# A change to a kernel

A Trainium2 kernel in Tile for eight cores. Each change is traced through the code before it is run; then its result is given, and at the end why.

## The inputs

From the reference program:

~~~python
D_MODEL = 1024
BATCH = 1
SEQ = 1024
DEPTH = 1
PLE_DIM = 256
N_DIFF_HEADS = 8
DIFF_HEAD_DIM = 64
DIFF_V_DIM = 2 * DIFF_HEAD_DIM
N_RET_HEADS = 4
RET_KEY_DIM = 128
RET_VAL_DIM = 2 * RET_KEY_DIM
D_FF = 4 * D_MODEL
Q_BLOCK = 128
RET_CHUNK = 128
EPS = 1e-6
DIFF_QK_W = N_DIFF_HEADS * 2 * DIFF_HEAD_DIM
DIFF_V_W = N_DIFF_HEADS * DIFF_V_DIM
RET_QK_W = N_RET_HEADS * RET_KEY_DIM
RET_V_W = N_RET_HEADS * RET_VAL_DIM
IN_SPLITS = (DIFF_QK_W, DIFF_QK_W, DIFF_V_W,
             RET_QK_W, RET_QK_W, RET_V_W, RET_V_W,
             D_MODEL, D_MODEL)
D_IN = sum(IN_SPLITS)
kernel_name = "hybrid_diffattn_retention_gated_block"
_drawn_inputs = setup_float32
def setup_float32(seed: int = 0) -> dict:
    key = jax.random.key(0)
    ks = jax.random.split(key, 24)
    f32 = jnp.float32
    nrm = lambda k, shape, s: (jax.random.normal(k, shape, f32) * s)
    gain = lambda k, shape: 1.0 + 0.02 * jax.random.normal(k, shape, f32)
    L = DEPTH
    return {
        "x": nrm(ks[0], (BATCH, SEQ, D_MODEL), 1.0),
        "p": nrm(ks[1], (DEPTH, BATCH, SEQ, PLE_DIM), 1.0),
        "g_mix": gain(ks[2], (L, D_MODEL)),
        "w_in": nrm(ks[3], (L, D_MODEL, D_IN), D_MODEL ** -0.5),
        "lam_q1": nrm(ks[4], (L, DIFF_HEAD_DIM), 0.1),
        "lam_k1": nrm(ks[5], (L, DIFF_HEAD_DIM), 0.1),
        "lam_q2": nrm(ks[6], (L, DIFF_HEAD_DIM), 0.1),
        "lam_k2": nrm(ks[7], (L, DIFF_HEAD_DIM), 0.1),
        "g_diff_sub": gain(ks[8], (L, DIFF_V_DIM)),
        "g_ret_sub": gain(ks[9], (L, N_RET_HEADS, RET_VAL_DIM)),
        "w_branch_diff": nrm(ks[10], (L, DIFF_V_W, D_MODEL), DIFF_V_W ** -0.5),
        "w_branch_ret": nrm(ks[11], (L, RET_V_W, D_MODEL), RET_V_W ** -0.5),
        "w_out": nrm(ks[12], (L, D_MODEL, D_MODEL), D_MODEL ** -0.5),
        "g_mlp": gain(ks[13], (L, D_MODEL)),
        "w_ff1": nrm(ks[14], (L, D_MODEL, D_FF), D_MODEL ** -0.5),
        "w_ff2": nrm(ks[15], (L, D_FF, D_MODEL), D_FF ** -0.5),
        "g_ple": gain(ks[16], (L, D_MODEL)),
        "w_ple_gate": nrm(ks[17], (L, D_MODEL, D_MODEL), D_MODEL ** -0.5),
        "w_ple": nrm(ks[18], (L, PLE_DIM, D_MODEL), PLE_DIM ** -0.5),
        "g_final": gain(ks[19], (D_MODEL,)),
    }
def setup_float32(seed=0):
    import zlib
    import numpy as np
    out = dict(_drawn_inputs(seed))
    spreads = {}
    factors = {'g_mix': 2.93,
     'lam_k1': 4.391,
     'lam_q2': 4.605,
     'g_diff_sub': 178.721,
     'g_ret_sub': 75.953,
     'g_mlp': 10.022,
     'g_ple': 200.0,
     'g_final': 22.994,
     'p': 8.0,
     'w_ple_gate': 8.0,
     'w_ple': 8.0}
    for name, (base, spread) in spreads.items():
        noise = np.random.default_rng([zlib.crc32(name.encode()), seed]).standard_normal(out[name].shape)
        drawn = base * np.exp(spread * noise) if base else spread * noise
        out[name] = __import__('jax').numpy.asarray(drawn.astype(out[name].dtype))
    for name, factor in factors.items():
        out[name] = (out[name] * factor).astype(out[name].dtype)
    return out
def setup_inputs():
    return {k: jnp.asarray(v).astype(jnp.bfloat16) for k, v in setup_float32(0).items()}
~~~

## The kernel

This version passes the check below.

~~~python
import numpy as np
from contextlib import ExitStack
import concourse.bass as bass
import concourse.tile as tile
from concourse import mybir
from concourse.libnrt import PhysicalAddress, get_dma_mask_from_physical, logical_to_physical_core_id
F32 = mybir.dt.float32
F16 = mybir.dt.float16
BF16 = mybir.dt.bfloat16
ACT = mybir.ActivationFunctionType
ALU = mybir.AluOpType
GROUPS = [list(range(8))]
EPS = 1e-6
P = 128
NT = 8
def input_shard_spec():
    return {}
def _tables():
    f = np.float64
    ident = np.eye(P, dtype=np.float16)
    q = np.arange(P)[:, None].astype(f)
    u = np.arange(1024)[None, :].astype(f)
    bias = np.zeros((8, P, 1024), np.float16)
    for h in range(8):
        slope = 2.0 ** (-(h + 1))
        dist = q + 896 - u
        bias[h] = np.where(dist >= 0, -slope * dist, -60000.0).astype(np.float16)
    m = np.arange(P).astype(f)
    dm = np.zeros((8, P, P), np.float16)
    cst = np.zeros((8, P, 2), np.float32)
    qd = np.zeros((8, P, P), np.float32)
    for c in range(8):
        g = np.log(1.0 - 2.0 ** (-5.0 - (c // 2)))
        dm[c] = np.where(m[None, :] >= m[:, None], np.exp(-g * (m[:, None] + 1)), 0.0)
        cst[c, :, 0] = np.exp(g * (P - 1 - m))
        cst[c, :, 1] = np.exp(g * P)
        qd[c] = 128 ** -0.5 if c % 2 else np.exp(g * (m + 1))[None, :]
    return ident, bias, dm, cst, qd
def kernel(tc, ins, outs):
    nc = tc.nc
    out = outs[0]
    ident_np, bias_np, dm_np, cst_np, qd_np = _tables()
    ident_d = nc.inline_tensor(ident_np, name="ident_tab")
    bias_d = nc.inline_tensor(bias_np, name="bias_tab")
    dm_d = nc.inline_tensor(dm_np, name="dm_tab")
    cst_d = nc.inline_tensor(cst_np, name="cst_tab")
    qd_d = nc.inline_tensor(qd_np, name="qd_tab")
    pid = nc.sync.partition_id()
    w_in = ins["w_in"]
    with ExitStack() as st:
        const = st.enter_context(tc.sbuf_pool(name="const", bufs=1))
        ring = st.enter_context(tc.sbuf_pool(name="ring", bufs=13))
        small = st.enter_context(tc.sbuf_pool(name="small", bufs=4))
        attn_stack = ExitStack()
        attn = attn_stack.enter_context(tc.sbuf_pool(name="attn", bufs=1))
        ps_stack = ExitStack()
        sps = ps_stack.enter_context(tc.psum_pool(name="sps", bufs=2))
        mm = ps_stack.enter_context(tc.psum_pool(name="mm", bufs=2))
        at = ps_stack.enter_context(tc.psum_pool(name="at", bufs=1))
        def slot(shape, dt=BF16):
            return ring.tile(shape, dt, name="w", tag="w")
        issued = []
        def weights(out, in_):
            if len(issued) > 2:
                nc.sync.value_load(issued[-3][0:1, 0, 0:2].bitcast(mybir.dt.int32))
            nc.sync.dma_start(out=out, in_=in_)
            issued.append(out)
        def load_cols(src):
            r = []
            for j in range(src.shape[1] // 512):
                t = slot([P, NT, 512])
                for k in (0, 4):
                    weights(out=t[:, k:k + 4, :], in_=src[k * P:(k + 4) * P, j * 512:(j + 1) * 512]
                                      .rearrange("(k p) c -> p k c", p=P))
                r.append(t)
            return r
        def w_sec(dst, off):
            nc.sync.dma_start(
                out=dst, in_=w_in[0, :, bass.ds(off, P)].rearrange("(k p) c -> p k c", p=P)
            )
        head = pid // 2
        ident = const.tile([P, P], F16, name="ident")
        xs = [slot([P, 4, 1024]) for _ in range(2)]
        def load_x(t):
            nc.sync.dma_start(out=xs[t // 4][:, t % 4, :], in_=ins["x"][0, t * P:(t + 1) * P, :])
        load_x(0)
        load_x(1)
        nc.sync.dma_start(out=ident[:], in_=ident_d[:, :])
        load_x(2)
        load_x(3)
        gmix = const.tile([8, P], BF16, name="gmix")
        nc.sync.dma_start(out=gmix[:], in_=ins["g_mix"][0, :].rearrange("(k p) -> k p", p=P))
        wq = slot([P, NT, 384])
        w_sec(wq[:, :, 0:128], pid * 128)
        w_sec(wq[:, :, 128:256], pid * 128 + 1024)
        for t in range(4, 8):
            load_x(t)
        w_sec(wq[:, :, 256:384], pid * 128 + 2048)
        biasT = attn.tile([P, 1024], F16, name="biasT")
        nc.sync.dma_start(out=biasT[:], in_=bias_d[bass.ds(pid, 1), :, :].rearrange("o p f -> p (o f)"))
        lamt = const.tile([P, 4, 64], BF16, name="lamt")
        for j, n in enumerate(("lam_q1", "lam_k1", "lam_q2", "lam_k2")):
            nc.sync.dma_start(out=lamt[:, j, :], in_=ins[n][0, :].partition_broadcast(P))
        wr = slot([P, NT, 128])
        w_sec(wr[:], head * 128 + (pid - head * 2) * 512 + 3072)
        qd = attn.tile([P, P], F32, name="qd")
        nc.sync.dma_start(out=qd[:], in_=qd_d[bass.ds(pid, 1), :, :].rearrange("o p f -> p (o f)"))
        wv = slot([P, NT, 256])
        w_sec(wv[:, :, 0:128], pid * 128 + 4096)
        w_sec(wv[:, :, 128:256], pid * 128 + 5120)
        dmT = attn.tile([P, P], F16, name="dmT")
        nc.sync.dma_start(out=dmT[:], in_=dm_d[bass.ds(pid, 1), :, :].rearrange("o p f -> p (o f)"))
        cst = const.tile([P, 2], F32, name="cst")
        nc.sync.dma_start(out=cst[:], in_=cst_d[bass.ds(pid, 1), :, :].rearrange("o p f -> p (o f)"))
        kdec, cdec = cst[:, 0:1], cst[:, 1:2]
        grow = const.tile([24, P], BF16, name="grow")
        for j, n in enumerate(("g_mlp", "g_ple", "g_final")):
            src = ins[n][:] if n == "g_final" else ins[n][0, :]
            nc.sync.dma_start(out=grow[j * 8:(j + 1) * 8, :], in_=src.rearrange("(k p) -> k p", p=P))
        gcol = const.tile([P, 2], BF16, name="gcol")
        nc.sync.dma_start(
            out=gcol[:, 1:2],
            in_=ins["g_ret_sub"].rearrange("l h v -> (l h v)")[bass.ds(pid * 128, 128)].rearrange("(p o) -> p o", o=1),
        )
        nc.sync.dma_start(out=gcol[:, 0:1], in_=ins["g_diff_sub"][0, :].rearrange("(p o) -> p o", o=1))
        hT = ring.tile([P, 2, NT, 512], F16, name="hT", tag="hT", bufs=1)
        misc = slot([P, 4, 1024])
        xown, pown = misc[:, 2, :], misc[:, 3, 0:256]
        nc.sync.dma_start(out=xown, in_=ins["x"][0, bass.ds(pid * 128, 128), :])
        nc.sync.dma_start(out=pown, in_=ins["p"][0, 0, bass.ds(pid * 128, 128), :])
        wga = load_cols(w_in[0, :, 6144:7168])
        wgr = load_cols(w_in[0, :, 7168:8192])
        wpl = misc[:, 0:2, :]
        nc.sync.dma_start(out=wpl, in_=ins["w_ple"][0, :, :].rearrange("(k p) c -> p k c", p=P))
        wbd = load_cols(ins["w_branch_diff"][0, :, :])
        wbr = load_cols(ins["w_branch_ret"][0, :, :])
        wo = load_cols(ins["w_out"][0, :, :])
        wf1 = load_cols(ins["w_ff1"][0, :, :])
        wf2 = {}
        for b, fh in ((0, 0), (1, 0), (0, 1), (1, 1), (2, 0), (2, 1), (3, 0), (3, 1)):
            t = wf2[b, fh] = slot([P, 16, 256])
            for k in (0, 8):
                r0 = fh * 2048 + k * P
                weights(out=t[:, k:k + 8, :], in_=ins["w_ff2"][0, r0:r0 + 1024, b * 256:(b + 1) * 256]
                                  .rearrange("(k p) c -> p k c", p=P))
        wpg = load_cols(ins["w_ple_gate"][0, :, :])
        nc.scalar.preload_act_table_set("natural_log_exp_and_others")
        G_MLP, G_PLE, G_RET, X3 = 1.0 / 16, 1.0 / 256, 1.0 / 4096, 1.0 / 16
        eps = const.tile([P, 4], F32, name="eps")
        for j, v in enumerate((EPS, EPS * G_MLP ** 2, EPS * G_PLE ** 2, EPS * G_RET ** 2)):
            nc.vector.memset(eps[:, j:j + 1], v)
        mhalf = const.tile([P, 1], F32, name="mhalf")
        nc.vector.memset(mhalf[:], -0.5)
        ones = const.tile([P, P], BF16, name="ones")
        nc.vector.memset(ones[:], 1.0)
        identb = const.tile([P, P], BF16, name="identb")
        nc.vector.tensor_copy(identb[:], ident[:])
        warm = attn.tile([P, 512], BF16, name="warm", tag="gr", bufs=1)
        nc.vector.memset(warm[:], 0.0)
        wps = mm.tile([P, 512], F32, name="wps", tag="mm")
        for _ in range(16):
            nc.tensor.matmul(wps[:], warm[:, 0:128], warm[:], start=True, stop=True)
        gc32 = const.tile([P, 2], F32, name="gc32")
        lprod = const.tile([P, 2, 64], F32, name="lprod")
        lsum = const.tile([P, 2], F32, name="lsum")
        lexp = const.tile([P, 2], F32, name="lexp")
        neglam = const.tile([P, 1], F32, name="neglam")
        gT = const.tile([P, 4, NT], F32, name="gT")
        def rsqrt(r):
            nc.gpsimd.tensor_tensor(r, r, mhalf[:], ALU.pow)
        def rstd_wide(r, ss, n, j=0):
            nc.scalar.activation(r, ss, ACT.Ln, scale=(1.0, G_MLP ** 2, (G_PLE / X3) ** 2, G_RET ** 2)[j] / n, bias=eps[:, j:j + 1])
            return nc.scalar.activation(r, r, ACT.Exp, scale=-0.5)
        qz = attn.tile([P, 2, 1024], F16, name="qz")
        nc.gpsimd.memset(qz[64:128, 0, :], 0.0)
        nc.gpsimd.memset(qz[0:64, 1, :], 0.0)
        kT = attn.tile([P, 1024], F16, name="kT")
        vv = attn.tile([P, NT, P], F16, name="vv")
        qkr = attn.tile([P, 2, 1024], F16, name="qkr")
        qrT, krT = qkr[:, 0, :], qkr[:, 1, :]
        vr = attn.tile([P, NT, P], F16, name="vr")
        def mean_sq(xt, on_dve):
            sq = attn.tile([P, 1024], BF16, name="sq", tag="pe", bufs=4)
            ss = small.tile([P, 1], F32, name="ss")
            if on_dve:
                nc.vector.tensor_tensor_reduce(out=sq[:], in0=xt, in1=xt, scale=1.0 / 1024, scalar=0.0,
                                               op0=ALU.mult, op1=ALU.add, accum_out=ss[:])
            else:
                nc.scalar.activation(sq[:], xt, ACT.Square, scale=1.0 / 32, accum_out=ss[:])
            r = small.tile([P, 1], F32, name="r")
            nc.gpsimd.tensor_scalar(r[:], ss[:], EPS, None, ALU.add)
            rsqrt(r[:])
            return r
        def h_pairs():
            h2 = [attn.tile([P, 2, 1024], F16, name="h", tag="lg", bufs=3) for _ in range(2)]
            return [h2[t // 2][:, t % 2, :] for t in range(4)]
        def scaled(h, c, t, r):
            nc.vector.tensor_scalar(h, xs[c][:, t, :], r[:], None, ALU.mult)
        def gains(src, j0, n):
            pg = at.tile([P, 32], BF16, name="pg", tag="pa")
            nc.tensor.transpose(pg[:, 0:n * 8], src[:], identb[0:n * 8, 0:n * 8])
            nc.vector.tensor_copy(gT[:, j0:j0 + n, :], pg[:, 0:n * 8].rearrange("p (j k) -> p j k", k=NT))
        def turned(c, hs):
            for k2 in range(4):
                pool, tag = ((mm, "mm"), (at, ("pa", "po")[k2 // 2]))[k2 % 2]
                pt = pool.tile([P, 2, 512], F16, name="pt", tag=tag)
                for k in range(2):
                    for t in range(4):
                        nc.tensor.transpose(pt[:, k, t * P:(t + 1) * P],
                                            hs[t][:, (k2 * 2 + k) * P:(k2 * 2 + k + 1) * P], ident[:])
                for k in range(2):
                    kk = k2 * 2 + k
                    if k2 % 2 == 0 or kk == 7:
                        nc.vector.tensor_scalar(hT[:, c, kk, :], pt[:, k, :], gT[:, 0, kk:kk + 1], None, ALU.mult)
                    else:
                        nc.scalar.activation(hT[:, c, kk, :], pt[:, k, :], ACT.Copy, scale=gT[:, 0, kk:kk + 1])
        def projT(w, j, c):
            ps = mm.tile([P, 512], F32, name="ps", tag="mm")
            for k in range(NT):
                nc.tensor.matmul(ps[:], w[:, k, j * P:(j + 1) * P], hT[:, c, k, :],
                                 start=(k == 0), stop=(k == NT - 1))
            return ps
        def proj_q(c):
            cs = slice(c * 512, (c + 1) * 512)
            ps = projT(wq, 0, c)
            nc.scalar.activation(qz[0:64, 0, cs], ps[0:64, :], ACT.Copy, scale=0.125)
            nc.vector.tensor_scalar(qz[64:128, 1, cs], ps[64:128, :], 0.125, None, ALU.mult)
        def proj_k(c):
            ps = projT(wq, 1, c)
            nc.scalar.copy(kT[:, c * 512:(c + 1) * 512], ps[:])
        def proj_v(c):
            ps = mm.tile([P, 4, P], F32, name="ps", tag="mm")
            for t in range(4):
                for k in range(NT):
                    nc.tensor.matmul(ps[:, t, :], hT[:, c, k, t * P:(t + 1) * P], wq[:, k, 256:384],
                                     start=(k == 0), stop=(k == NT - 1))
            nc.vector.tensor_copy(vv[:, c * 4:c * 4 + 4, :], ps[:])
        yaT = attn.tile([P, NT, P], F16, name="yaT")
        def att_scores(i):
            n = (i + 1) * P
            l2 = small.tile([P, 2], F32, name="l2")
            pexp = []
            for c in range(2):
                lg = attn.tile([P, 1024], F32, name="lg", tag="lg", bufs=3)
                last = 3.0e38
                for n0 in range(0, n, 512):
                    n1 = min(n, n0 + 512)
                    sc = sps.tile([P, 512], F32, name="sc", tag="sc")
                    nc.tensor.matmul(sc[:, :n1 - n0], qz[:, c, i * P:(i + 1) * P], kT[:, n0:n1], start=True, stop=True)
                    mx = small.tile([P, 1], F32, name="mx", bufs=6)
                    nc.vector.tensor_tensor_reduce(
                        out=lg[:, n0:n1], in0=sc[:, :n1 - n0], in1=biasT[:, 1024 - n + n0:1024 - n + n1], scale=-1.0,
                        scalar=last, op0=ALU.add, op1=ALU.min, accum_out=mx[:])
                    last = mx[:]
                pe = attn.tile([P, 1024], F16, name="pe", tag="pe", bufs=4)
                nc.scalar.activation(pe[:, :n], lg[:, :n], ACT.Exp, scale=-1.0, bias=mx[:], accum_out=l2[:, c:c + 1])
                pexp.append(pe)
            return pexp, l2
        def att_out(i, pexp, l2):
            n = (i + 1) * P
            rec = small.tile([P, 2], F32, name="rec")
            nc.vector.reciprocal(rec[:], l2[:])
            p0, p1 = pexp
            dg = attn.tile([P, 2, P], F16, name="dg", tag="dg", bufs=2)
            nc.vector.tensor_scalar(dg[:, 0, :], ident[:], rec[:, 0:1], None, ALU.mult)
            nc.vector.tensor_scalar(dg[:, 1, :], ident[:], rec[:, 1:2], neglam[:], ALU.mult, ALU.mult)
            aT = attn.tile([P, NT, P], F16, name="aT", tag="aT", bufs=2)
            for k0 in range(0, i + 1, 4):
                k1 = min(k0 + 4, i + 1)
                pool, tag = ((at, "pa"), (mm, "rt"))[k0 // 4]
                pa = pool.tile([P, 4, P], F32, name="pa", tag=tag)
                for k in range(k0, k1):
                    for c, pe in enumerate((p0, p1)):
                        nc.tensor.matmul(pa[:, k - k0, :], pe[:, k * P:(k + 1) * P], dg[:, c, :], start=(c == 0), stop=(c == 1))
                nc.scalar.copy(aT[:, k0:k1, :], pa[:, 0:k1 - k0, :])
            po = at.tile([P, 2, P], F32, name="po", tag="po")
            for k in range(i + 1):
                nc.tensor.matmul(po[:, 0, :], vv[:, k, :], aT[:, k, :], start=(k == 0), stop=(k == i))
            sq2 = attn.tile([P, P], BF16, name="sq2", tag="sq2", bufs=2)
            nc.scalar.activation(sq2[:], po[:, 0, :], ACT.Square)
            nc.tensor.matmul(po[:, 1, :], ones[:], sq2[:], start=True, stop=True)
            rb = attn.tile([P, P], F32, name="rb", tag="rb", bufs=2)
            rstd_wide(rb[:], po[:, 1, :], 128)
            nc.vector.scalar_tensor_tensor(yaT[:, i, :], po[:, 0, :], gc32[:, 0:1], rb[:], ALU.mult, ALU.mult)
        pend = []
        def attention(i):
            if i < NT:
                pend.append((i, *att_scores(i)))
            if i == NT or len(pend) > 1:
                att_out(*pend.pop(0))
        msg = attn.tile([P, NT, 128], F32, name="msg")
        yrT, ssr = msg[:, :, 0:64].bitcast(F16), msg[:, :, 64:128].bitcast(BF16)
        R = attn.tile([P, NT, P], F32, name="R")
        def sigmoid(ps):
            e = attn.tile([P, 512], F32, name="e", tag="e", bufs=2)
            nc.scalar.activation(e[:], ps, ACT.Exp, scale=-1.0)
            nc.vector.tensor_scalar(e[:], e[:], 1.0e30, 1.0, ALU.min, ALU.add)
            nc.scalar.activation(e[:], e[:], ACT.Ln)
            return e
        def proj_ret(c):
            cs = slice(c * 512, (c + 1) * 512)
            ps = mm.tile([P, 4, P], F32, name="ps", tag="mm")
            for t in range(4):
                for k in range(NT):
                    nc.tensor.matmul(ps[:, t, :], hT[:, c, k, t * P:(t + 1) * P], wv[:, k, 0:128],
                                     start=(k == 0), stop=(k == NT - 1))
            nc.scalar.copy(vr[:, c * 4:c * 4 + 4, :], ps[:])
            ps = projT(wv, 1, c)
            gr = attn.tile([P, 512], F16, name="gr", tag="gr", bufs=1)
            nc.vector.tensor_scalar(gr[:], ps[:], gc32[:, 1:2], None, ALU.mult)
            e = sigmoid(ps[:])
            nc.scalar.activation(e[:], e[:], ACT.Exp, scale=-1.0)
            nc.vector.tensor_tensor(sil[:, cs], gr[:], e[:], ALU.mult)
        def proj_qk():
            mine = attn.tile([P, 1024], F16, name="mine", tag="mine", bufs=1)
            peer = attn.tile([P, 1024], F16, name="peer", tag="peer", bufs=1)
            for c in range(2):
                ps = projT(wr, 0, c)
                nc.vector.tensor_tensor(mine[:, c * 512:(c + 1) * 512].rearrange("p (j r) -> p j r", j=4),
                                        ps[:].rearrange("p (j r) -> p j r", j=4),
                                        qd[:].unsqueeze(1).broadcast_to([P, 4, P]), ALU.mult)
            with tc.collective(replica_groups=GROUPS, shared_outs=[peer[:]], sems=1, stream="pair") as cc:
                for arm in tc.SwitchCoreId([mybir.EngineType.Pool], n=256):
                    rank = arm.logical % 8
                    me, to = (logical_to_physical_core_id(arm.logical - rank + q, arm.node_id_4, trn_type="TRN2")
                              for q in (rank, rank ^ 1))
                    addr = PhysicalAddress.from_phys(to, node_id=arm.node_id_4)
                    cc.remote_dma(peer[:], mine[:], remote_sem=cc.sems[0], pid=addr.pnc, routing_id=addr.rid,
                                  dma_engine_mask=get_dma_mask_from_physical(me, to))
                    cc.wait_inc(cc.sems[0], bin(get_dma_mask_from_physical(to, me)).count("1"), acquire=[peer[:]])
            me = nc.gpsimd.partition_id()
            nc.gpsimd.tensor_copy(qkr[:, bass.ds(me % 2, 1), :], mine[:].unsqueeze(1))
            nc.gpsimd.tensor_copy(qkr[:, bass.ds(1 - me % 2, 1), :], peer[:].unsqueeze(1))
        def retention(c):
            ps = mm.tile([P, 4, P], F32, name="ps", tag="rt")
            pk = mm.tile([P, 4, P], F16, name="pk", tag="rt")
            for j in range(4):
                cs = slice((c * 4 + j) * P, (c * 4 + j + 1) * P)
                nc.tensor.matmul(ps[:, j, :], krT[:, cs], qrT[:, cs], start=True, stop=True)
            for j in range(4):
                cs = slice((c * 4 + j) * P, (c * 4 + j + 1) * P)
                nc.tensor.transpose(pk[:, j, :], krT[:, cs], ident[:])
            s16 = attn.tile([P, 4, P], F16, name="s16", tag="s16", bufs=2)
            nc.vector.tensor_tensor(s16[:], ps[:], dmT[:].unsqueeze(1).broadcast_to([P, 4, P]), ALU.mult)
            kd = attn.tile([P, 4, P], F16, name="kd", tag="kd", bufs=2)
            nc.scalar.activation(kd[:], pk[:], ACT.Copy, scale=kdec)
            pr = mm.tile([P, 4, P], F32, name="pr", tag="rt")
            for j in range(4):
                nc.tensor.matmul(pr[:, j, :], kd[:, j, :], vr[:, c * 4 + j, :], start=True, stop=True)
            for j in range(4):
                i = c * 4 + j
                if i == NT - 1:
                    break
                if i == 0:
                    nc.vector.tensor_copy(R[:, 1, :], pr[:, 0, :])
                else:
                    nc.vector.scalar_tensor_tensor(R[:, i + 1, :], R[:, i, :], cdec, pr[:, j, :], ALU.mult, ALU.add)
            rs = slice(c * 4 + 1, min(c * 4 + 5, NT))
            nc.vector.tensor_copy(R16[:, rs, :], R[:, rs, :])
            po = mm.tile([P, 4, P], F32, name="po", tag="rt")
            for j in range(4):
                i = c * 4 + j
                cs = slice(i * P, (i + 1) * P)
                nc.tensor.matmul(po[:, j, :], vr[:, i, :], s16[:, j, :], start=True, stop=(i == 0))
                if i > 0:
                    nc.tensor.matmul(po[:, j, :], R16[:, i, :], qrT[:, cs], start=False, stop=True)
            c4 = slice(c * 4, c * 4 + 4)
            sq4 = attn.tile([P, 4, P], BF16, name="sq4", tag="sq4", bufs=1)
            nc.scalar.activation(sq4[:], po[:], ACT.Square)
            nc.vector.tensor_tensor(yrT[:, c4, :], po[:], sil[:, c * 512:(c + 1) * 512].rearrange("p (j r) -> p j r", j=4), ALU.mult)
            p2 = mm.tile([P, 4, P], F32, name="p2", tag="rt")
            nc.tensor.matmul(p2[:], ones[:], sq4[:], start=True, stop=True)
            nc.scalar.copy(ssr[:, c4, :], p2[:])
        def a2a(*pairs):
            with tc.collective(replica_groups=GROUPS, shared_outs=[d[:] for d, _ in pairs], sems=len(pairs)) as cc:
                for sem, (dst, src) in zip(cc.sems, pairs):
                    inc = cc.remote_dma_broadcast_einops(dst[:], src[:], remote_sem=sem, rearrange="R p S f -> S p R f")
                    cc.wait_inc(sem, inc, acquire=[dst[:]])
        xT = const.tile([P, NT, P], BF16, name="xT")
        hown = attn.tile([P, NT, P], F16, name="hown")
        pT = attn.tile([P, 2, P], F16, name="pT")
        xg = const.tile([P, NT, P], F16, name="xg")
        def own_rows():
            pt = mm.tile([P, NT, P], BF16, name="ptx", tag="rt")
            for k in range(NT):
                nc.tensor.transpose(pt[:, k, :], xown[:, k * P:(k + 1) * P], identb[:])
            nc.vector.tensor_copy(xT[:], pt[:])
            me = nc.gpsimd.partition_id()
            nc.gpsimd.tensor_copy(hown[:].unsqueeze(1), hT[:, bass.ds(me // 4, 1), :, bass.ds((me % 4) * P, P)])
            p16 = attn.tile([P, 256], F16, name="p16")
            nc.vector.tensor_copy(p16[:], pown)
            ppt = mm.tile([P, 2, P], F16, name="ppt", tag="rt")
            for k in range(2):
                nc.tensor.transpose(ppt[:, k, :], p16[:, k * P:(k + 1) * P], ident[:])
            nc.vector.tensor_copy(pT[:], ppt[:])
            nc.gpsimd.tensor_tensor(xg[:], xT[:], gT[:, 1, :].unsqueeze(2).broadcast_to([P, NT, P]), ALU.mult)
        hp = const.tile([P, 1024], F16, name="hp")
        def ple_rows():
            for hf in range(2):
                ps = mm.tile([P, 512], F32, name="ps", tag="mm")
                for k in range(2):
                    nc.tensor.matmul(ps[:], pT[:, k, :], wpl[:, k, hf * 512:(hf + 1) * 512], start=(k == 0), stop=(k == 1))
                nc.scalar.activation(hp[:, hf * 512:(hf + 1) * 512], ps[:], ACT.Copy, scale=0.5 * X3)
        with tc.manual_schedule(engines={mybir.EngineType.DVE, mybir.EngineType.Activation, mybir.EngineType.Pool}):
            h0, h1 = h_pairs(), h_pairs()
            rs = [mean_sq(xs[0][:, t, :], t == 1) for t in range(4)]
            scaled(h0[0], 0, 0, rs[0])
            scaled(h0[1], 0, 1, rs[1])
            gains(gmix, 0, 1)
            scaled(h0[2], 0, 2, rs[2])
            scaled(h0[3], 0, 3, rs[3])
            turned(0, h0)
            rs = [mean_sq(xs[1][:, 0, :], False), mean_sq(xs[1][:, 1, :], True)]
            proj_q(0)
            rs.append(mean_sq(xs[1][:, 2, :], False))
            scaled(h1[0], 1, 0, rs[0])
            scaled(h1[1], 1, 1, rs[1])
            proj_k(0)
            rs.append(mean_sq(xs[1][:, 3, :], False))
            scaled(h1[2], 1, 2, rs[2])
            proj_v(0)
            scaled(h1[3], 1, 3, rs[3])
            turned(1, h1)
        gains(grow, 1, 3)
        nc.vector.tensor_scalar(gT[:, 1, :], gT[:, 1, :], G_MLP, None, ALU.mult)
        nc.vector.tensor_scalar(gT[:, 2, :], gT[:, 2, :], G_PLE / X3, None, ALU.mult)
        nc.vector.tensor_scalar(gc32[:, 0:1], gcol[:, 0:1], 0.8, None, ALU.mult)
        nc.vector.tensor_scalar(gc32[:, 1:2], gcol[:, 1:2], G_RET, None, ALU.mult)
        for j in range(2):
            nc.vector.tensor_tensor(lprod[:, j, :], lamt[:, 2 * j, :], lamt[:, 2 * j + 1, :], ALU.mult)
        nc.vector.reduce_sum(lsum[:], lprod[:], axis=mybir.AxisListType.X)
        nc.scalar.activation(lexp[:], lsum[:], ACT.Exp)
        nc.vector.scalar_tensor_tensor(neglam[:], lexp[:, 1:2], -0.2, lexp[:, 0:1], ALU.add, ALU.subtract)
        attention(0)
        attention(1)
        proj_q(1)
        proj_k(1)
        proj_v(1)
        attention(2)
        attention(3)
        proj_qk()
        R16 = attn.tile([P, NT, P], F16, name="R16", tag="mine", bufs=1)
        sil = attn.tile([P, 1024], F16, name="sil", tag="peer", bufs=1)
        own_rows()
        attention(4)
        attention(5)
        proj_ret(0)
        attention(6)
        retention(0)
        attention(7)
        proj_ret(1)
        attention(8)
        ple_rows()
        retention(1)
        rmsg = ring.tile([P, NT, 128], F32, name="rmsg", tag="hT", bufs=1)
        yaA = const.tile([P, NT, P], F16, name="yaA")
        yrR, ssA = rmsg[:, :, 0:64].bitcast(F16), rmsg[:, :, 64:128].bitcast(BF16)
        a2a((yaA, yaT), (rmsg, msg))
        sg = const.tile([P, 2, NT, P], F16, name="sg")
        for a, w in ((0, wga), (1, wgr)):
            for hf in range(2):
                ps = mm.tile([P, 4, P], F32, name="ps", tag="mm")
                for j in range(4):
                    for k in range(NT):
                        nc.tensor.matmul(ps[:, j, :], w[hf][:, k, j * P:(j + 1) * P], hown[:, k, :],
                                         start=(k == 0), stop=(k == NT - 1))
                e = sigmoid(ps[:].rearrange("p j r -> p (j r)"))
                nc.scalar.activation(sg[:, a, hf * 4:hf * 4 + 4, :], e[:].rearrange("p (j r) -> p j r", j=4), ACT.Exp, scale=-1.0)
        ps_stack.close()
        attn_stack.close()
        late = st.enter_context(tc.sbuf_pool(name="late", bufs=1, reuse_waits="tile"))
        rp = st.enter_context(tc.psum_pool(name="rp", bufs=8, reuse_waits="tile"))
        def bank():
            return rp.tile([P, 512], F32, name="b", tag="b")
        def stage(w, rhs, evict, ks=6):
            pss = [bank() for _ in range(4)]
            for lo, hi in ((0, ks), (ks, NT)):
                for n in range(4):
                    for k in range(lo, hi):
                        nc.tensor.matmul(pss[n][:, 0:P], w[0][:, k, n * P:(n + 1) * P], rhs[:, k, :],
                                         start=(k == 0), stop=(k == NT - 1))
                    if hi == NT:
                        evict(n, pss[n][:, 0:P])
            for n in range(4, 8):
                ps = bank()
                for k in range(NT):
                    nc.tensor.matmul(ps[:, 0:P], w[1][:, k, (n - 4) * P:(n - 3) * P], rhs[:, k, :],
                                     start=(k == 0), stop=(k == NT - 1))
                evict(n, ps[:, 0:P])
        gB = late.tile([P, 1024], BF16, name="gB")
        nc.sync.dma_start(out=gB[:], in_=ins["g_final"][:].partition_broadcast(P))
        order = ExitStack()
        order.enter_context(tc.manual_schedule(engines={mybir.EngineType.PE, mybir.EngineType.Activation, mybir.EngineType.DVE}))
        mr = late.tile([P, NT, P], F32, name="mr")
        m16 = late.tile([P, NT, P], F16, name="m16")
        later = []
        def flush(keep=0):
            while len(later) > keep:
                later.pop(0)()
        ssH = late.tile([P, 4, P], F32, name="ssH")
        def ev_diff(n, ps):
            nc.vector.tensor_tensor(mr[:, n, :], ps, sg[:, 0, n, :], ALU.mult)
            if n == 3:
                for h in (0, 2):
                    nc.vector.tensor_tensor(ssH[:, h:h + 2, :], ssA[:, 2 * h:2 * h + 4:2, :], ssA[:, 2 * h + 1:2 * h + 4:2, :], ALU.add)
                    rstd_wide(ssH[:, h:h + 2, :], ssH[:, h:h + 2, :], 256, 3)
            if n in (4, 6):
                h = n - 4
                yh = yrR[:, 2 * h:2 * h + 4, :].rearrange("p (h o) r -> p h o r", o=2)
                nc.vector.tensor_tensor(yh, yh, ssH[:, h:h + 2, :].unsqueeze(2).broadcast_to([P, 2, 2, P]), ALU.mult)
        def ev_ret(n, ps):
            t = late.tile([P, P], F32, name="t", tag="t", bufs=3)
            nc.vector.tensor_tensor(t[:], ps, sg[:, 1, n, :], ALU.mult)
            flush()
            later.append(lambda: nc.vector.tensor_tensor(m16[:, n, :], t[:], mr[:, n, :], ALU.add))
        stage(wbd, yaA, ev_diff)
        stage(wbr, yrR, ev_ret, 4)
        flush()
        x1T = late.tile([P, NT, P], F32, name="x1T")
        x1g = late.tile([P, NT, P], F16, name="x1g")
        ss1 = bank()
        def ev_out(n, ps):
            nc.vector.scalar_tensor_tensor(x1g[:, n, :], ps, gT[:, 1, n:n + 1], xg[:, n, :], ALU.mult, ALU.add)
            nc.vector.tensor_tensor(x1T[:, n, :], ps, xT[:, n, :], ALU.add)
            sq = late.tile([P, P], BF16, name="sqb", tag="sqb", bufs=8)
            nc.scalar.activation(sq[:], x1T[:, n, :], ACT.Square)
            if n >= 4:
                flush(2)
            later.append(lambda: nc.tensor.matmul(ss1[:, 0:P], ones[:], sq[:], start=(n == 0), stop=(n == NT - 1)))
        stage(wo, m16, ev_out)
        fT = late.tile([P, 32, P], F16, name="fT")
        r1 = late.tile([P, P], F32, name="r1")
        def ev_ff1(f0, ps, nf):
            u = late.tile([P, nf, P], F32, name="u", tag=f"u{nf}", bufs=2)
            nc.vector.tensor_tensor(u[:], ps, r1[:].unsqueeze(1).broadcast_to([P, nf, P]), ALU.mult)
            nc.vector.scalar_tensor_tensor(fT[:, f0:f0 + nf, :], u[:], 0.0, u[:], ALU.max, ALU.mult)
        pss = [bank() for _ in range(4)]
        for lo, hi in ((0, 6), (6, NT)):
            for j in range(4):
                for k in range(lo, hi):
                    nc.tensor.matmul(pss[j][:, 0:P], wf1[0][:, k, j * P:(j + 1) * P], x1g[:, k, :],
                                     start=(k == 0), stop=(k == NT - 1))
                if lo and j == 0:
                    flush()
        rstd_wide(r1[:], ss1[:, 0:P], 1024, 1)
        nc.scalar.activation(small.tile([P, 1], F32, name="tl")[:], r1[:, 0:1], ACT.Tanh)
        nc.gpsimd.tensor_scalar(x1T[:], x1T[:], X3, None, ALU.mult)
        for j in range(4):
            ev_ff1(j, pss[j][:, 0:P].unsqueeze(1), 1)
        for b in range(1, 8):
            ps = bank()
            for j in range(4):
                for k in range(NT):
                    nc.tensor.matmul(ps[:, j * P:(j + 1) * P], wf1[b][:, k, j * P:(j + 1) * P], x1g[:, k, :],
                                     start=(k == 0), stop=(k == NT - 1))
            ev_ff1(b * 4, ps[:].rearrange("p (j r) -> p j r", j=4), 4)
        x2T = late.tile([P, NT, P], F16, name="x2T")
        x2g = late.tile([P, NT, P], F16, name="x2g")
        ss2 = bank()
        x2r = rp.tile([P, NT, P], F16, name="x2r", tag="b")
        def ev_ff2(n, ps):
            nc.vector.scalar_tensor_tensor(x2T[:, n, :], ps, X3, x1T[:, n, :], ALU.mult, ALU.add)
            nc.vector.tensor_scalar(x2g[:, n, :], x2T[:, n, :], gT[:, 2, n:n + 1], None, ALU.mult)
            sq = late.tile([P, P], BF16, name="sqb", tag="sqb", bufs=8)
            nc.scalar.activation(sq[:], x2T[:, n, :], ACT.Square)
            def sums():
                nc.tensor.matmul(ss2[:, 0:1], sq[:], ones[:, 0:1], start=(n == 0), stop=(n == NT - 1))
                nc.tensor.transpose(x2r[:, n, :], x2T[:, n, :], ident[:])
            if n >= 4:
                flush(1)
            later.append(sums)
        def ff2_half(ps, n, fh):
            w = wf2[n // 2, fh]
            for f in range(16):
                nc.tensor.matmul(ps[:, 0:P], w[:, f, (n % 2) * P:(n % 2 + 1) * P], fT[:, fh * 16 + f, :],
                                 start=(fh == 0 and f == 0), stop=(fh == 1 and f == 15))
        pss = [bank() for _ in range(4)]
        for fh in range(2):
            for n in range(4):
                ff2_half(pss[n], n, fh)
                if fh:
                    ev_ff2(n, pss[n][:, 0:P])
        for n in range(4, 8):
            ps = bank()
            ff2_half(ps, n, 0)
            ff2_half(ps, n, 1)
            ev_ff2(n, ps[:, 0:P])
        xh = late.tile([P, 1024], F16, name="xh")
        x3 = late.tile([P, 1024], F16, name="x3")
        x3g = late.tile([P, 1024], F16, name="x3g")
        r2 = late.tile([P, 1], F32, name="r2")
        ssc = late.tile([P, 4], F32, name="ssc")
        pre = late.tile([P, 1], F32, name="pre")
        def gate(ps, g, ks):
            for k in ks:
                nc.tensor.matmul(ps[:, 0:256], x2g[:, k, :], wpg[g // 2][:, k, (g % 2) * 256:(g % 2 + 1) * 256],
                                 start=(k == 0), stop=(k == NT - 1))
        pps = [bank() for _ in range(5)]
        gate(pps[0], 0, range(7))
        flush()
        nc.vector.tensor_scalar(r2[:], ss2[:, 0:1], 4 * (G_PLE / X3) ** 2 / 1024, 4 * EPS * G_PLE ** 2, ALU.mult, ALU.add)
        rsqrt(r2[:])
        gate(pps[0], 0, range(7, 8))
        x2f = x2r[:].rearrange("p j r -> p (j r)")
        for hf in range(2):
            c5 = slice(hf * 512, (hf + 1) * 512)
            nc.vector.tensor_tensor(xh[:, c5], x2f[:, c5], hp[:, c5], ALU.add)
        for g in (1, 2):
            gate(pps[g], g, range(NT))
        for h in range(2):
            for k in range(NT):
                nc.tensor.matmul(pps[3 + h][:, 0:P], x2g[:, k, :], wpg[1][:, k, 256 + h * P:384 + h * P],
                                 start=(k == 0), stop=(k == NT - 1))
        CUT = (0, 256, 512, 768, 896, 1024)
        cols = [slice(a, b) for a, b in zip(CUT, CUT[1:])]
        ths = {}
        def tanh(g):
            ths[g] = late.tile([P, 256], F16, name="th", tag="th", bufs=3)[:, 0:CUT[g + 1] - CUT[g]]
            nc.scalar.activation(ths[g], pps[g][:, 0:CUT[g + 1] - CUT[g]], ACT.Tanh, scale=r2[:])
        def square(g):
            nc.scalar.activation(late.tile([P, 256], BF16, name="sqc", tag="sqc", bufs=2)[:], x3[:, cols[g]],
                                 ACT.Square, scale=1.0 / 32, accum_out=ssc[:, g:g + 1])
        def gated(g):
            nc.vector.tensor_tensor(ths[g], ths[g], hp[:, cols[g]], ALU.mult)
        def summed(g):
            nc.vector.tensor_tensor(x3[:, cols[g]], ths[g], xh[:, cols[g]], ALU.add)
        def gained(g, eng):
            eng.tensor_tensor(x3g[:, cols[g]], x3[:, cols[g]], gB[:, cols[g]], ALU.mult)
        tanh(0)
        tanh(1)
        gated(0)
        summed(0)
        square(0)
        gained(0, nc.gpsimd)
        gated(1)
        tanh(2)
        summed(1)
        square(1)
        gained(1, nc.gpsimd)
        tanh(3)
        gated(2)
        nc.vector.scalar_tensor_tensor(pre[:], ssc[:, 0:1], EPS * X3 * X3, ssc[:, 1:2], ALU.add, ALU.add)
        summed(2)
        tanh(4)
        square(2)
        gained(2, nc.gpsimd)
        gated(3)
        summed(3)
        gated(4)
        summed(4)
        nc.vector.tensor_tensor(pre[:], pre[:], ssc[:, 2:3], ALU.add)
        cols[3:] = [slice(768, 1024)]
        r3 = ssc[:, 3:4]
        nc.vector.tensor_tensor_reduce(out=late.tile([P, 256], BF16, name="sqd")[:], in0=x3[:, cols[3]], in1=x3[:, cols[3]],
                                       scale=1.0 / 1024, scalar=pre[:], op0=ALU.mult, op1=ALU.add, accum_out=r3)
        rsqrt(r3)
        gained(3, nc.vector)
        W = 1024 // 4
        yo = late.tile([P, 1024], BF16, name="yo")
        for c0 in range(0, 1024, W):
            if c0 < 640:
                nc.vector.tensor_scalar(yo[:, c0:c0 + W], x3g[:, c0:c0 + W], r3, None, ALU.mult)
            else:
                nc.scalar.activation(yo[:, c0:c0 + W], x3g[:, c0:c0 + W], ACT.Copy, scale=r3)
        order.close()
        near = slot([P, 4, 3, W])
        far = ring.tile([P, 4, 4, W], BF16, name="far", tag="hT", bufs=1)
        NEAR = [(near[:, c], slice(0, P), c * W, W) for c in range(4)]
        FAR = [(far[:, c], slice(0, P), c * W, W) for c in range(4)]
        with tc.collective(replica_groups=GROUPS, shared_outs=[near[:], far[:]], sems=8) as cc:
            for arm in tc.SwitchCoreId([mybir.EngineType.Pool], n=256):
                rank = arm.logical % 8
                phys = [logical_to_physical_core_id(arm.logical - rank + q, arm.node_id_4, trn_type="TRN2") for q in range(8)]
                to = PhysicalAddress.from_phys(phys[0], node_id=arm.node_id_4)
                masks = [get_dma_mask_from_physical(q, phys[0]) for q in phys]
                if rank == 0:
                    cc.wait_entry_barrier(synchronizes=[near[:], far[:]])
                    for pieces, sems, ranks in ((NEAR, cc.sems[:4], (1, 2, 3)), (FAR, cc.sems[4:], (4, 5, 6, 7))):
                        for (dst, rows, _, _), sem in zip(pieces, sems):
                            cc.wait_inc(sem, sum(bin(masks[q]).count("1") for q in ranks), acquire=[dst[rows]])
                else:
                    pieces, sems, first = (NEAR, cc.sems[:4], 1) if rank < 4 else (FAR, cc.sems[4:], 4)
                    for (dst, rows, c0, n), sem in zip(pieces, sems):
                        cc.remote_dma(dst[rows, rank - first, :], yo[rows, c0:c0 + n], remote_sem=sem, pid=to.pnc,
                                      routing_id=to.rid, dma_engine_mask=masks[rank])
        with tc.If(pid == 0):
            nc.sync.dma_start(out=out[0, 0:P, :], in_=yo[:])
            turns = [(*piece, *who) for pair in zip(NEAR, FAR) for piece, who in zip(pair, ((1, 3), (4, 4)))]
            for src, rows, c0, n, first, ranks in turns:
                dst = out[0, first * P:(first + ranks) * P, c0:c0 + n].rearrange("(r p) f -> p r f", p=P)
                nc.sync.dma_start(out=dst[rows], in_=src[rows])
~~~

## The check

Each version is built for the chip and then run in the instruction-level simulator with its race detector on. The run must end, and the outputs must be finite and agree with the reference within bounds. A version can fail by a data race, a semaphore race, a deadlock, NaN or inf, wrong values, a read of memory that it has not written, or a refusal by the build. The simulator fills memory that was never written with NaN and refuses most reads of bytes that still belong to an earlier tile. Tile gives a tile its slot at its first write; tiles of one tag take their slots in the order in which the code first writes them, while other ready work may be reordered; a deadlock over slots is found when the kernel is built.

## Change 1, to the kernel above

~~~diff
--- before.py
+++ after.py
@@ -291,12 +291,10 @@
         msg = attn.tile([P, NT, 128], F32, name="msg")
         yrT, ssr = msg[:, :, 0:64].bitcast(F16), msg[:, :, 64:128].bitcast(BF16)
         R = attn.tile([P, NT, P], F32, name="R")
-        def sigmoid(ps):
-            e = attn.tile([P, 512], F32, name="e", tag="e", bufs=2)
-            nc.scalar.activation(e[:], ps, ACT.Exp, scale=-1.0)
-            nc.vector.tensor_scalar(e[:], e[:], 1.0e30, 1.0, ALU.min, ALU.add)
-            nc.scalar.activation(e[:], e[:], ACT.Ln)
-            return e
+        def sigmoid(e, ps):
+            nc.scalar.activation(e, ps, ACT.Exp, scale=-1.0)
+            nc.vector.tensor_scalar(e, e, 1.0e30, 1.0, ALU.min, ALU.add)
+            nc.scalar.activation(e, e, ACT.Ln)
         def proj_ret(c):
             cs = slice(c * 512, (c + 1) * 512)
             ps = mm.tile([P, 4, P], F32, name="ps", tag="mm")
@@ -308,7 +306,8 @@
             ps = projT(wv, 1, c)
             gr = attn.tile([P, 512], F16, name="gr", tag="gr", bufs=1)
             nc.vector.tensor_scalar(gr[:], ps[:], gc32[:, 1:2], None, ALU.mult)
-            e = sigmoid(ps[:])
+            e = attn.tile([P, 512], F32, name="e", tag="e", bufs=2)
+            sigmoid(e[:], ps[:])
             nc.scalar.activation(e[:], e[:], ACT.Exp, scale=-1.0)
             nc.vector.tensor_tensor(sil[:, cs], gr[:], e[:], ALU.mult)
         def proj_qk():
@@ -464,8 +463,7 @@
                     for k in range(NT):
                         nc.tensor.matmul(ps[:, j, :], w[hf][:, k, j * P:(j + 1) * P], hown[:, k, :],
                                          start=(k == 0), stop=(k == NT - 1))
-                e = sigmoid(ps[:].rearrange("p j r -> p (j r)"))
-                nc.scalar.activation(sg[:, a, hf * 4:hf * 4 + 4, :], e[:].rearrange("p (j r) -> p j r", j=4), ACT.Exp, scale=-1.0)
+                nc.vector.tensor_scalar(sg[:, a, hf * 4:hf * 4 + 4, :], ps[:], 6.0e4, -6.0e4, ALU.min, ALU.max)
         ps_stack.close()
         attn_stack.close()
         late = st.enter_context(tc.sbuf_pool(name="late", bufs=1, reuse_waits="tile"))
@@ -498,8 +496,15 @@
             while len(later) > keep:
                 later.pop(0)()
         ssH = late.tile([P, 4, P], F32, name="ssH")
+        def gate_of(a, hf):
+            g = sg[:, a, hf * 4:hf * 4 + 4, :]
+            e = late.tile([P, 4, P], F32, name="e", tag="e", bufs=2)
+            sigmoid(e[:], g)
+            nc.scalar.activation(g, e[:], ACT.Exp, scale=-1.0)
         def ev_diff(n, ps):
             nc.vector.tensor_tensor(mr[:, n, :], ps, sg[:, 0, n, :], ALU.mult)
+            if n in (1, 2):
+                gate_of(1, n - 1)
             if n == 3:
                 for h in (0, 2):
                     nc.vector.tensor_tensor(ssH[:, h:h + 2, :], ssA[:, 2 * h:2 * h + 4:2, :], ssA[:, 2 * h + 1:2 * h + 4:2, :], ALU.add)
@@ -513,6 +518,8 @@
             nc.vector.tensor_tensor(t[:], ps, sg[:, 1, n, :], ALU.mult)
             flush()
             later.append(lambda: nc.vector.tensor_tensor(m16[:, n, :], t[:], mr[:, n, :], ALU.add))
+        gate_of(0, 0)
+        gate_of(0, 1)
         stage(wbd, yaA, ev_diff)
         stage(wbr, yrR, ev_ret, 4)
         flush()
~~~

### Trace

1. The diff, hunk by hunk.
- `sigmoid` takes `(e, ps)`, allocates nothing and returns nothing.
- `proj_ret` allocates `e` itself from `attn`, tag `"e"`, two slots, [P,512] F32.
- In the loop over `wga`/`wgr`, sigmoid and final `Exp` go. One DVE `tensor_scalar` puts a clamped F16 copy of `ps` into `sg[:, a, hf*4:hf*4+4, :]`.
- `gate_of(a, hf)` is new. It uses `late` tag `"e"`, two slots of [P,4,P] F32, and rewrites a quarter of `sg` in place.
- `ev_diff` calls `gate_of(1, n - 1)` at n = 1 and 2.
- `gate_of(0, 0)` and `gate_of(0, 1)` run before `stage(wbd, yaA, ev_diff)`.

2. Names and `proj_ret`. Is any caller left on the old signature? The callers are `proj_ret` with `sigmoid(e[:], ps[:])` and `gate_of` with `sigmoid(e[:], g)`; the third call is deleted. In `proj_ret`, `ps` is [P,512] and `e` is [P,512] from the same pool and tag as before. The sequence is still Exp, min/add, Ln, Exp(-), product into `sil`. The four instructions are identical to the old ones, so this hunk changes nothing in the machine.

3. The clamp as an instruction. `ps` is an `mm` tile [P,4,P] F32 in PSUM, one bank; the output is [P,4,P] F16 in SBUF. VectorE may read PSUM, and the only tensor input is that one; the narrow write goes to SBUF, so the PSUM word rule does not apply. Both scalars are immediates. The bounds of 6.0e4 lie below F16's largest value, 65504, so the cast cannot give inf. Its matmuls finish the group with `stop=(k == NT - 1)` per j, and the read covers the whole tile, so it depends on all 32 matmuls. All 512 columns are written by j = 0..3. The operand is legal.

4. Which gate quarters get finished, and before which read? The loop writes (a,hf) = (0,0), (0,1), (1,0), (1,1), filling `sg` rows 0..7 for both a. `gate_of(0,0)` turns rows 0..3 of a=0 and `gate_of(0,1)` rows 4..7, both in code order before `stage(wbd, ...)`. So `ev_diff(0)` reads `sg[:, 0, 0, :]` after its rewrite, n = 4 reads row 4 from the second call, n = 7 likewise. `ev_diff(1)` calls `gate_of(1,0)`, `ev_diff(2)` calls `gate_of(1,1)`. The first read of a=1 is `ev_ret(0)` in `stage(wbr, yrR, ev_ret, 4)`, after all eight `ev_diff` calls. Each quarter is converted exactly once: four calls, four distinct pairs. No raw pre-activation reaches a product.

5. Is the rewrite in place ordered? In `gate_of` the first `Exp` reads `g` on ACT and writes `e`; DVE does `tensor_scalar(e, e, 1.0e30, 1.0, ...)`; ACT does `Ln`, then `activation(g, e[:], ACT.Exp, scale=-1.0)` writes `g`. The read of `g` comes three dependent steps before the write, across a DVE round trip. Then DVE reads `sg` in `ev_diff`, a RAW from ACT. All these are tile accesses with visible patterns, so Tile supplies the semaphores. `e` shares its exact footprint for input and output, with no partial overlap of the kind the Trainium skill warns of for VectorE's 2-port modes. Shapes: `g` is [P,4,P] and `e[:]` is [P,4,P], equal without rearranging.

6. Can the manual order of ACT, DVE and PE lock? ACT order: Exp00, Ln00, Exp00, Exp01, Ln01, Exp01, then those of (1,0), (1,1), then `rstd_wide` at n = 3. DVE order: min00, min01, mr0, mr1, min10, mr2, min11, mr3, ... Check: min00 waits Exp00; Ln00 waits min00; mr0 waits Exp of (0,0) and PE. At n = 1, mr1 waits PE's `pss[1]`, then min10 waits ACT's Exp10, which needs only the clamp of (1,0) and an `e` slot. No ACT instruction waits on a DVE instruction placed after one that waits on ACT. PE waits only for banks: four for `pss`, up to four more for n = 4..7, then `wbr` tiles wait for evictions on DVE, which depend on nothing PE does later. Each edge points backward in code order.

7. `e` slots in `late`. Four first writes: (0,0) slot 0, (0,1) slot 1, (1,0) needs slot 0, (1,1) needs slot 1. The last reader of the first `e` is the final Exp of `gate_of(0,0)`, earlier on ACT than Exp10, and it depends on nothing after itself. Slot 1 follows the same course. No cycle over slots.

8. Do `late` tiles now overlie live `attn` bytes? `e` may land where `msg`, `yaT` or `hown` lay. Readers of `hown` are the gate matmuls, before the close; `yaT` and `msg` are sources of `a2a`, issued before the close. `late` is opened with `reuse_waits="tile"`, so a first write waits for the overlapped tile's accessors. If `e` waits for the send, ACT stalls; does the send need anything of ACT later? `a2a` takes only `yaT` and `msg`, both written before. A stall, with no way back to itself.

9. PSUM under the new reader. The old gate `ps` was freed by ACT's first Exp; the new one is freed by DVE's clamp, the sole reader. The next `mm` tile, or an `rp` bank after the close, must wait on that clamp, which is a tracked access on the tile, and `rp` too carries `reuse_waits="tile"`. No second engine reads this `ps`.

10. Space. The addition in `late` is 2 × 2048 = 4096 bytes. By item `late` comes to about 49 KB before it, 53 KB after, against roughly 72 KB of `attn` in the same region, which is released. The sum of const, ring (13 × 8192 + 16384) and `late` is some 191 KB, clear of 208.

11. Values. The gate's argument has spread about 2.9, since `g_mix` is scaled by 2.93 and `w_in` by D_MODEL ** -0.5; extremes near 16. Clamping does nothing. F16 rounding is at most about 0.001 below 4 and 0.004 from 8 to 16, giving a relative sigmoid error below half a percent only where the gate is tiny on the negative side. `Exp(-g)` stays near 1e7 at most; Ln of 1+e is ≥ 0, and the final Exp lies in (0,1]. Nothing infinite.

12. Activation tables. Exp, Ln and Square surround the moved calls; Exp and Ln share `natural_log_exp_and_others` according to the Trainium skill, and the block runs well before the first `Tanh`. No missing function in sight.

13. Weighing. No fault was met. The riskiest new access is the in-place rewrite of `sg[:, 1, ...]` inside `ev_diff`, read later by `ev_ret`; it is closed by `if n in (1, 2): gate_of(1, n - 1)` preceding `stage(wbr, yrR, ev_ret, 4)`. Second comes the first write of `e` over old `attn` bytes, closed by `reuse_waits="tile"`. The forecast is that the version passes.

Verdict before the run: it passes the check (chance of passing: 91 in 100).

### Result

The version passed the check.

## Why change 1 passed

A near version deadlocked:

~~~text
concourse.bass_interp.DeadlockException: Deadlock detected!
Tile ps_1908 (needed by I-1909, InstMatmult from kernel.py::465) is waiting for a slot of tag 'mm' of pool 'mm' (bufs=2); all of that tag's slots are held by ps_1840, ps_1874.
Tile w_264 (needed by I-267, InstDMACopy from kernel.py::66) is waiting for a slot of tag 'w' (without tag= or offset=, a tile's tag is its name) of pool 'ring' (bufs=13); all of that tag's slots are held by w_172, w_179, w_187, w_194, w_201, w_208, w_215, w_222, w_229, w_236, w_243, w_250, w_257.
If the tiles on a line above must be live at the same time, raise bufs= for their tag or give some of them another tag.
[cut]
~~~

From that version to this one:

~~~diff
--- before.py
+++ after.py
@@ -457,5 +457,4 @@
         a2a((yaA, yaT), (rmsg, msg))
         sg = const.tile([P, 2, NT, P], F16, name="sg")
-        gl = slot([P, 2, NT, P], F32)
         for a, w in ((0, wga), (1, wgr)):
             for hf in range(2):
@@ -465,5 +464,5 @@
                         nc.tensor.matmul(ps[:, j, :], w[hf][:, k, j * P:(j + 1) * P], hown[:, k, :],
                                          start=(k == 0), stop=(k == NT - 1))
-                nc.vector.tensor_copy(gl[:, a, hf * 4:hf * 4 + 4, :], ps[:])
+                nc.vector.tensor_scalar(sg[:, a, hf * 4:hf * 4 + 4, :], ps[:], 6.0e4, -6.0e4, ALU.min, ALU.max)
         ps_stack.close()
         attn_stack.close()
@@ -499,7 +498,8 @@
         ssH = late.tile([P, 4, P], F32, name="ssH")
         def gate_of(a, hf):
-            g = gl[:, a, hf * 4:hf * 4 + 4, :]
-            sigmoid(g, g)
-            nc.scalar.activation(sg[:, a, hf * 4:hf * 4 + 4, :], g, ACT.Exp, scale=-1.0)
+            g = sg[:, a, hf * 4:hf * 4 + 4, :]
+            e = late.tile([P, 4, P], F32, name="e", tag="e", bufs=2)
+            sigmoid(e[:], g)
+            nc.scalar.activation(g, e[:], ACT.Exp, scale=-1.0)
         def ev_diff(n, ps):
             nc.vector.tensor_tensor(mr[:, n, :], ps, sg[:, 0, n, :], ALU.mult)
~~~

The place most likely to break is where the raw gate values wait until `gate_of` converts them. Here they go into `sg`, a `const` tile that draws on no shared ring, through `nc.vector.tensor_scalar(sg[:, a, hf * 4:hf * 4 + 4, :], ps[:], 6.0e4, -6.0e4, ALU.min, ALU.max)`. The clamp therefore waits only for its matmuls, and the `mm` bank is released.

The near version put them in `gl = slot([P, 2, NT, P], F32)`, tag `w` of `ring`. By the stated rule, tiles of one tag are first written in code order. The kernel writes 34 `w` tiles before that point (2 xs, wq, wr, wv, misc, 2 each of wga, wgr, wbd, wbr, wo, then 8 wf1, 8 wf2, 2 wpg), so `gl` would be 35th. Its first write had to wait for weights that only the later stages release.

The message shows both ends. `ps_1840` and `ps_1874` held both `mm` slots, so `ps_1908` had none. `w_264` waited for a ring whose 13 slots were all held. The `ps` ids lie 34 apart, one gate tile each (the tile, 32 matmuls and a copy), and line 465 is the gate matmul, so the third gate tile was the stuck one. The only reader of the two held banks is `nc.vector.tensor_copy(gl[...], ps[:])`, which had no slot for `gl`, since `gl` comes after `w_264` in the order of its tag. The ring's next slots, those of `wgr`, are freed by the third and fourth gate tiles themselves, and the rest by the stages after the gates, so the wait closed on itself.

The trace in hindsight. Step 9 came nearest to it: the clamp frees its bank. It did not state that `sg` sits in `const`, outside the `w` ring, which is the difference the near version exposes.

Step 6 is false where it says "no ACT instruction waits on a DVE instruction placed after one that waits on ACT". `Ln` of (0,1) waits for the min of (0,1), which follows the min of (0,0), and that waits for ACT's `Exp`. The order is still free of a cycle because each such wait leads to an earlier ACT instruction. Step 6 is also false where it says that PE waits only for banks: the matmuls also wait for their weights, for `yaA` and `rmsg` from `a2a`, and, in `stage(wbr, yrR, ev_ret, 4)`, for the products that DVE writes into `yrR` at n = 4 and 6. Those waits too point backward in code order. Step 2 lists five instructions and calls them four; all five are unchanged.

Step 8 rested on what `reuse_waits="tile"` does, which is not printed. The pass settles slots, space and values for this check; the chip was not run.

To carry over. When a change holds values in a shared slot ring until later stages, count the tiles of that tag first written before it and check whether freeing their slots needs those later stages; a tile outside the ring, as `sg` is here, avoids that wait.
